# A change to a kernel

A Trainium2 kernel in Tile. Each change is traced through the code before it is run; then its result is given, and at the end why.

## The inputs

From the reference program:

~~~python
D_MODEL = 1024
BATCH = 1
SEQ = 512
DEPTH = 2
CHUNK = 64
N_META = 16
N_EVEN = (DEPTH + 1) // 2
N_ODD = DEPTH // 2
EPS = 1e-6
D_FF = 4 * D_MODEL
HG_HEADS = 4
HG_K = 128
HG_V = (D_MODEL // 2) // HG_HEADS
HG_KW = HG_HEADS * HG_K
HG_VW = HG_HEADS * HG_V
MLA_HEADS = 4
NOPE = 128
ROPE = 64
V_DIM = (D_MODEL // 2) // MLA_HEADS
QK_DIM = NOPE + ROPE
Q_RANK = 256
KV_RANK = 256
ROPE_THETA = 10000.0
Q_BLOCK = 128
IN_SPLITS = (HG_KW, 2 * HG_KW, 2 * HG_KW + HG_VW, 2 * HG_KW + 2 * HG_VW,
             2 * HG_KW + 2 * HG_VW + Q_RANK, 2 * HG_KW + 2 * HG_VW + Q_RANK + KV_RANK)
IN_COLS = 2 * HG_KW + 2 * HG_VW + Q_RANK + KV_RANK + ROPE
POOL_WINDOWS = (2, 4, 8, 16)
POOL_GROUPS = len(POOL_WINDOWS)
POOL_G = D_MODEL // POOL_GROUPS
DEPTH_2 = 1
A_HEADS = 8
A_HEAD_DIM = 64
A_WIDTH = A_HEADS * A_HEAD_DIM
IDX_HEADS = 8
IDX_DIM = 32
INDEX_TOPK = 256
SPARSE_Q_BLOCK = 64
N_BUCKETS = 32
MAX_DISTANCE = 128
B_HEADS = 4
B_KEY_DIM = 64
B_VAL_DIM = 128
GATE_RANK = 16
def setup_inputs(seed=0):
    out = dict(first_inputs(seed))
    for name, value in second_inputs(seed + 1).items():
        if name != "x":
            out[name + "_2"] = value
    return out
def setup_inputs(seed=0):
    import zlib
    import numpy as np
    out = dict(_drawn_inputs(seed))
    spreads = {}
    factors = {'hgrn_out_norm': 3.963,
     'mla_q_a_norm': 8.0,
     'mla_kv_a_norm': 6.273,
     'q_norm': 7.853,
     'k_norm': 8.0,
     'norm1_g_2': 4.542,
     'q_norm_g_2': 8.0,
     'k_norm_g_2': 8.0,
     'gla_gate_b_2': 3.396,
     'gla_out_norm_g_2': 6.771,
     'norm2_g_2': 5.343,
     'b_router_group_2': 8.0,
     'b_router_expert_2': 18.685}
    for name, (base, spread) in spreads.items():
        noise = np.random.default_rng([zlib.crc32(name.encode()), seed]).standard_normal(out[name].shape)
        drawn = base * np.exp(spread * noise) if base else spread * noise
        out[name] = __import__('jax').numpy.asarray(drawn.astype(out[name].dtype))
    for name, factor in factors.items():
        out[name] = (out[name] * factor).astype(out[name].dtype)
    return out
~~~

## The kernel

This version passes the check below. Parts that the changes do not touch are left out, as marked.

~~~python
from contextlib import ExitStack
import numpy as np
import concourse.bass as bass
import concourse.tile as tile
from concourse import mybir
F32 = mybir.dt.float32
F32R = mybir.dt.float32r
I32 = mybir.dt.int32
U8 = mybir.dt.uint8
AF = mybir.ActivationFunctionType
OP = mybir.AluOpType
AX = mybir.AxisListType
# ... lines 13 to 15 left out
NM = 16
# ... lines 17 to 33 left out
CAP = 64
EB = 4
# ... lines 36 to 90 left out
def _vec_layout():
    off = 0
    for name, n in (("mix0", 8), ("mlp0", 8), ("mix1", 8), ("mlp1", 8), ("norm1", 8), ("norm2", 8), ("pscale", 8),
                    ("lb", 4), ("hgain", 1), ("cqg", 2), ("ckvg", 2), ("qgn", 1), ("qgt", 1), ("kgn", 1), ("kgt", 1),
                    ("qa_g", 1), ("ka_g", 1), ("ggain", 1)):
        VEC[name] = (off, n)
        off += n
    return off
# ... lines 99 to 161 left out
class Ker:
# ... lines 163 to 218 left out
    def dense(self, hu, blks, xh, xl, n=T, acc=None, first=True, last=True):
# ... lines 220 to 232 left out
        for i, (b, x_h, x_l) in enumerate(zip(blks, xh, xl)):
# ... lines 234 to 282 left out
    def vec(self, name, j=0, rows=128):
        o, _ = VEC[name]
        return self.vecs[:rows, o + j:o + j + 1]
# ... lines 286 to 305 left out
        self.psum = E(ExitStack())
# ... lines 307 to 345 left out
    def rstd(self, ss, n, row=True, mid=lambda: None):
        nc = self.nc
        meta = n == T
        off = NM if meta else 0
        tt = ([(0, NM, 0)] if meta else []) + [(off + 128 * i, 128, 1 + i) for i in range(NT)]
# ... lines 351 to 374 left out
        nc.vector.tensor_copy(rb[:, off:off + 512], pr)
        if meta:
            pr2 = self.psb()
            nc.tensor.transpose(pr2[:, :128], y[:, 0:1].to_broadcast([128, 128]), self.ident)
            nc.vector.tensor_copy(rb[:, :NM], pr2[:, :NM])
        return rb[:, :n], y
    def xpair(self, n=T):
        return (self.p_x.tile([128, T], F32R, name="xh")[:, :n], self.p_x.tile([128, T], F32R, name="xl")[:, :n])
    def xsplit(self, h, gname, n=T, first=lambda k: None):
        nc = self.nc
        xh, xl = [], []
        for k in range(8):
            first(k)
            hi, lo = self.xpair(n)
            nc.scalar.activation(hi, h[k], AF.Copy, scale=self.vec(gname, k))
            nc.vector.scalar_tensor_tensor(lo, h[k], self.vec(gname, k), hi.bitcast(F32), op0=OP.mult, op1=OP.subtract)
            xh.append(hi)
            xl.append(lo)
        return xh, xl
    def rstd_rows(self, out, ps, dim):
        nc = self.nc
        nc.scalar.activation(out, ps, AF.Ln, scale=1.0 / dim, bias=self.epsb)
        nc.scalar.activation(out, out, AF.Exp, scale=-0.5)
    def ones_sum(self, pairs, n=T):
        nc = self.nc
        if n == T:
            pm = self.pm()
            for s in range(2):
                for i, (l, r) in enumerate(pairs):
                    nc.tensor.matmul(pm[:, s, :H2], l, r[:, s * H2:(s + 1) * H2], start=i == 0, stop=i == len(pairs) - 1)
            return pm[:, :, :H2]
        ps = self.psb()
        for i, (l, r) in enumerate(pairs):
            nc.tensor.matmul(ps, l, r, start=i == 0, stop=i == len(pairs) - 1)
        return ps
    def silu(self, z, out, tmp=None):
        nc = self.nc
        a = (tmp or self.tmp)(z.shape[-1])
        nc.vector.scalar_tensor_tensor(a, z, -1.0, z, op0=OP.mult, op1=OP.min)
        nc.scalar.activation(a, a, AF.Exp)
        nc.scalar.activation(a, a, AF.Ln, bias=1.0)
        nc.vector.scalar_tensor_tensor(a, z, 0.0, a, op0=OP.min, op1=OP.subtract)
        nc.scalar.activation(a, a, AF.Exp)
        nc.vector.tensor_mul(out, z, a)
    def to_tokens(self, src, dst, meta=True):
        nc = self.nc
        off = NM if meta else 0
        pt = self.psb()
        for j in range(NT):
            nc.tensor.transpose(pt[:, j * 128:(j + 1) * 128], src[:, off + j * 128:off + (j + 1) * 128], self.ident)
        nc.scalar.copy(dst[:, 0:4, :], pt.rearrange("p (a b) -> p a b", a=4))
        if meta:
            pt2 = self.psb()
            nc.tensor.transpose(pt2[:, :128], src[:, :128], self.ident)
            nc.gpsimd.memset(dst[:, 4, :], 0.0)
            nc.scalar.copy(dst[:NM, 4, :], pt2[:NM, :128])
    def level(self, i, b, c, k, q, n, off, tmp=None):
        nc = self.nc
        w = LEVELS[i]
        o = 0 if (off == 0 or w <= 8) else off
        x = (tmp or self.tmp)(n)
        def v(ap):
            return ap[:, o:].rearrange("p (n two b) -> p n two b", two=2, b=w)
        x4, b4, q4 = v(x), v(b), v(q)
        mid = b4[:, :, 0, w - 1:w].to_broadcast([128, (n - o) // (2 * w), w])
        if c is not None:
            nc.vector.tensor_add(x4[:, :, 0, :], v(c)[:, :, 0, :], mid)
        else:
            nc.vector.tensor_sub(x4[:, :, 0, :], mid, b4[:, :, 0, :])
        nc.vector.tensor_sub(x4[:, :, 1, :], b4[:, :, 1, :], mid)
        nc.scalar.activation(x[:, o:], x[:, o:], AF.Exp)
        if c is None:
            nc.vector.tensor_mul(x4[:, :, 0, :], x4[:, :, 0, :], v(k)[:, :, 0, :])
        nc.vector.tensor_mul(x4[:, :, 1, :], x4[:, :, 1, :], q4[:, :, 1, :])
        return x
    def second(self, ap, i):
        w = LEVELS[i]
        if len(ap.shape) == 2:
            return ap.rearrange("p (n two b) -> p n two b", two=2, b=w)[:, :, 1, :]
        return ap.rearrange("p j (n two b) -> p j n two b", two=2, b=w)[:, :, :, 1, :]
    def att_level(self, i, x, rows, off, ats):
        nc = self.nc
# ... lines 457 to 465 stand in the diff
            nc.vector.copy_predicated(self.second(at, i), m, pa[:, :256].rearrange("p (j n b) -> p j n b", j=4, b=w))
    def att_diag(self, k, q, rows, off, ats):
        nc = self.nc
        pas = [self.psb() for _ in rows]
        for j in range(NT):
            sl = slice(off + j * 128, off + (j + 1) * 128)
            for pa, r in zip(pas, rows):
                nc.tensor.matmul(pa[:, j * 128:(j + 1) * 128], k[r, sl], q[r, sl], start=True, stop=True)
        for pa, at in zip(pas, ats):
            nc.vector.tensor_mul(at, pa.rearrange("p (a b) -> p a b", a=4), self.ident[:, None, :].to_broadcast([128, 4, 128]))
    def layer0(self):
        nc, tc = self.nc, self.tc
        h = self.h
        w0 = []
        def first(k):
            nc.sync.dma_start(h[k], self.a["xT"][:, k, :])
            if k == 0:
                w0.append(self.hu(cols("w_in", 512), parts=2))
        xh, xl = self.xsplit(h, "mix0", first=first)
        nc.sync.dma_start(self.c128, self.a["c128"].rearrange("p (a b) -> p a b", a=4))
        self.rb2 = None
        self.o = h
        with ExitStack() as es:
            p1 = es.enter_context(tc.tile_pool(name="l0", bufs=1))
            lat, st, mla = {}, [{} for _ in range(4)], {}
            oh, ol = [None] * 8, [None] * 8
            items = {}
            for hd in range(4):
                for n, it in zip("FVQ", self.hgrn_proj(p1, hd, st[hd])):
                    items[n + str(hd)] = it
                items["G%d" % hd] = self.hgrn_gate(p1, hd, st[hd])
            for n, it in zip(("A0", "A1", "B0", "B1", "K0"), self.mla_latent(p1, lat)):
                items[n] = it
            items["F0"] = (lambda: w0[0],) + items["F0"][1:]
            def need(have, keys, t):
                turns = 0
                while not all(k in have for k in keys):
                    turns += 1
                    assert turns < 1000
                    yield
                yield from t()
            other = {"H": lambda i: need(st[i], ("kk", "q", "v"), lambda: self.hgrn_head(p1, i, st[i])),
                     "M": lambda i: need(mla, ("vt",),
                                       lambda: self.mla_tile(p1, mla, i) if i < 4 else self.mla_meta(p1, mla)),
                     "U": lambda i: need(lat, ("keys", "lat0", "lat1"), lambda: self.mla_up(p1, lat, mla)),
                     "W": lambda i: self.w_out1(oh, ol, range(4, 8), (4, 6)),
                     "X": lambda i: self.w_out1(oh, ol, range(4), (4, 6)),
                     "Y": lambda i: self.w_out1(oh, ol, range(8), (0, 2), False)}
            def thread(tokens):
                seq = []
                for t in tokens.split() + [None]:
                    if t in items:
                        seq.append(items[t])
                        continue
                    if seq:
                        yield from self.dense_seq(seq, xh, xl)
                        seq = []
                    if t:
                        yield from other[t[0]](int(t[1]))
            for n, ws in enumerate(WEAVES):
                if n == 1:
                    self.banks(2, 4)
                    msk = self.tmp(384).rearrange("p (a b) -> p a b", a=6)
                    nc.gpsimd.dma_start(msk, self.a["msk"])
                    nc.vector.tensor_copy(self.msk, msk)
                self.weave(*[(thread(th), m) for th, m in ws])
    def w_out1(self, oh, ol, ks, cs, split=True):
        nc = self.nc
        h = self.h
        n = len(ks)
        if split:
            for k in ks:
                oh[k], ol[k] = self.xpair()
                self.split(oh[k], ol[k], self.o[k])
                nc.sync.dma_start(h[k], self.a["xT"][:, k, :])
            yield
        for c in cs:
            w = self.hu([("w_out", k, (c + j) * 128) for j in range(2) for k in ks]) if n == 4 else None
            for j in range(2):
                if n == 8:
# ... lines 546 to 563 left out
        nc.scalar.activation(e, e, AF.Exp)
        nc.vector.reciprocal(r, e)
        nc.vector.tensor_mul(r, r, e)
        nc.vector.tensor_sub(self.lb, r, r)
        nc.vector.tensor_scalar(self.oml, self.lb, -1.0, 1.0, op0=OP.mult, op1=OP.add)
        nc.scalar.activation(self.loml, self.oml, AF.Ln)
    def hgrn_proj(self, p1, hd, st):
        nc = self.nc
        b8 = list(range(8))
        def forget(pm):
            if hd == 0:
                self.lower_bound(p1)
            zf = self.tmp()
            nc.vector.tensor_mul(self.v2(zf), pm, self.rows0())
            l1 = self.tmp()
            nc.vector.scalar_tensor_tensor(l1, zf, -1.0, zf, op0=OP.mult, op1=OP.min)
            nc.scalar.activation(l1, l1, AF.Exp)
            nc.scalar.activation(l1, l1, AF.Ln, bias=1.0)
            ls = self.tmp()
            nc.vector.scalar_tensor_tensor(ls, zf, 0.0, l1, op0=OP.min, op1=OP.subtract)
            lk = self.tmp()
            nc.vector.scalar_tensor_tensor(lk, zf, 0.0, l1, op0=OP.max, op1=OP.add)
            nc.vector.tensor_scalar(lk, lk, -1.0, self.loml[:, hd:hd + 1], op0=OP.mult, op1=OP.add)
            kk = p1.tile([128, T], F32, name="kk", bufs=2)
            nc.scalar.activation(kk, lk, AF.Exp)
            w = self.tmp()
            nc.vector.tensor_scalar(w, ls, -80.0, None, op0=OP.max)
            nc.scalar.activation(w, w, AF.Exp, scale=-1.0)
            nc.scalar.activation(w, w, AF.Ln, scale=self.lb[:, hd:hd + 1], bias=self.oml[:, hd:hd + 1])
            nc.vector.tensor_add(ls, ls, w)
            b = p1.tile([128, T], F32, name="b", bufs=2)
            nc.vector.tensor_tensor_scan(b, self.cmask, ls, 0.0, op0=OP.mult, op1=OP.add)
            c = p1.tile([128, T], F32, name="c", bufs=2)
            nc.vector.tensor_sub(c, lk, b)
            st.update(kk=kk, b=b, c=c)
        def query(pm):
            q = p1.tile([128, T], F32, name="q", bufs=2)
            zq = self.tmp()
            nc.vector.tensor_mul(self.v2(zq), pm, self.rows0())
            self.silu(zq, q)
            st["q"] = q
        def value(pm):
            zi = self.tmp()
            nc.vector.tensor_mul(self.v2(zi), pm, self.rows0())
            st["v"] = p1.tile([128, 5, 128], F32, name="v", bufs=2)
            return lambda: self.to_tokens(zi, st["v"])
        return [(cols("w_in", c + hd * 128), b8, f) for c, f in ((512, forget), (1024, value), (0, query))]
    def hgrn_gate(self, p1, hd, st):
        def gate(pm):
            zg = self.tmp()
            self.nc.vector.tensor_mul(self.v2(zg), pm, self.rows0())
            st["g"] = p1.tile([128, T], F32, name="g")
            self.silu(zg, st["g"])
        return cols("w_in", 1536 + hd * 128), list(range(8)), gate
    def hgrn_head(self, p1, hd, st):
        nc = self.nc
        kk, b, c, q, v = (st[n] for n in ("kk", "b", "c", "q", "v"))
        ks = self.tmp()
        e3 = ks[:, NM:].rearrange("p (c n) -> p c n", n=64)
        c3 = c[:, NM:].rearrange("p (c n) -> p c n", n=64)
        b3 = b[:, NM:].rearrange("p (c n) -> p c n", n=64)
        nc.vector.tensor_add(e3, c3, b3[:, :, 63:64].to_broadcast([128, 8, 64]))
        nc.vector.tensor_scalar(ks[:, :NM], c[:, :NM], b[:, NM - 1:NM], None, op0=OP.add)
        nc.scalar.activation(ks, ks, AF.Exp)
        dec = p1.tile([128, 8], F32, name="dec", bufs=2)
        nc.scalar.activation(dec, b3[:, :, 63], AF.Exp)
        at = p1.tile([128, 4, 128], F32, name="at")
        am = p1.tile([128, NM], F32, name="am")
        al = [slice(0, 128)]
        self.att_diag(kk, q, al, NM, [at])
        pa = self.psb()
        nc.tensor.matmul(pa[:, :NM], kk[:, :128], q[:, :NM], start=True, stop=True)
        nc.vector.tensor_mul(am, pa[:, :NM], self.ident[:, :NM])
        x = self.level(0, b, c, None, q, T, NM)
        yield
        kt = p1.tile([128, 5, 128], F32, name="kt")
        self.to_tokens(ks, kt)
        for i in range(6):
            nxt = self.level(i + 1, b, c, None, q, T, NM) if i < 5 else None
            yield
# ... lines 644 to 650 stand in the diff
            x = nxt
        qp = self.tmp()
        nc.scalar.activation(qp, b, AF.Exp)
        nc.vector.tensor_mul(qp, qp, q)
        yield
        ps = [self.psb() for _ in range(2)]
        new = [ps[ch % 2][:, ch // 2 * 128:(ch // 2 + 1) * 128] for ch in range(8)]
        nc.tensor.matmul(new[0], kt[:, 4, :], v[:, 4, :], start=True, stop=True, skip_group_check=True)
        for ch in range(1, 8):
            j, par = divmod(ch - 1, 2)
            r = slice(par * 64, par * 64 + 64)
            nc.tensor.matmul(new[ch], kt[r, j, :], v[r, j, :], start=True, stop=True, skip_group_check=True)
        sts = []
        for ch in range(8):
            s1 = p1.tile([128, 128], F32, name="st", bufs=8)
            if ch == 0:
                nc.vector.tensor_copy(s1, new[ch])
            else:
                nc.vector.scalar_tensor_tensor(s1, sts[-1], dec[:, ch - 1:ch], new[ch], op0=OP.mult, op1=OP.add)
            sts.append(s1)
            if ch % 2:
                yield
        yield
        po = self.psb()
        for ch in range(8):
            j, par = divmod(ch, 2)
            if par == 0:
                nc.tensor.matmul(po[:, j * 128:(j + 1) * 128], v[:, j, :], at[:, j, :], start=True, stop=False,
                                 skip_group_check=True)
            nc.tensor.matmul(po[:, ch * 64:(ch + 1) * 64], sts[ch], qp[:, NM + ch * 64:NM + (ch + 1) * 64], start=False,
                             stop=par == 1, skip_group_check=True)
        pom = self.psb()
        nc.tensor.matmul(pom[:, :NM], v[:, 4, :], am, start=True, stop=True)
        o = self.tmp()
        nc.scalar.copy(o[:, NM:], po)
        nc.scalar.copy(o[:, :NM], pom[:, :NM])
        sq = self.tmp()
        nc.scalar.activation(sq, o, AF.Square)
        yield
        yield
        pn = self.ones_sum([(self.ones, sq)])
        ro = self.tmp()
        self.rstd_rows(self.v2(ro), pn, 128)
        while "g" not in st:
            yield
        g = st["g"]
        nc.vector.scalar_tensor_tensor(g, o, self.vec("hgain"), g, op0=OP.mult, op1=OP.mult)
        nc.vector.tensor_mul(self.o[hd], g, ro)
        yield
    def mla_latent(self, p1, out):
        nc = self.nc
        b8 = list(range(8))
        rope = p1.tile([128, 2, T], F32, name="rope")
        zs, sqs = {}, {}
        lat = [([], []), ([], [])]
        def norm(which, gname):
            pn = self.ones_sum([(self.ones, sqs[which, 0]), (self.ones, sqs[which, 1])])
            r = self.tmp()
            self.rstd_rows(self.v2(r), pn, 256)
            for j in range(2):
                z = zs[which, j]
                nc.vector.scalar_tensor_tensor(z, z, self.vec(gname, j), r, op0=OP.mult, op1=OP.mult)
                hi = p1.tile([128, T], F32R, name=f"lh{which}{j}")
                lo = p1.tile([128, T], F32R, name=f"ll{which}{j}")
                self.split(hi, lo, z)
                lat[which][0].append(hi)
                lat[which][1].append(lo)
            out["lat%d" % which] = 1
        def latent(pm, which, j, gname):
            z = self.tmp()
            nc.vector.tensor_mul(self.v2(z), pm, self.rows0())
            sq = self.tmp()
            nc.scalar.activation(sq, z, AF.Square)
            zs[which, j], sqs[which, j] = z, sq
            if j == 1:
                return lambda: norm(which, gname)
        def keys(pm):
            nc.sync.dma_start(rope, self.a["rope"].rearrange("p (a b) -> p a b", a=2))
            kr = self.tmp()
            nc.vector.tensor_mul(self.v2(kr), pm, self.rows0())
# ... lines 731 to 751 left out
    def mla_up(self, p1, lt, out):
# ... lines 753 to 778 left out
        def q_nope(pm, h):
# ... lines 780 to 783 left out
            rows = slice(h % 2 * 64, h % 2 * 64 + 64)
            nc.vector.tensor_add(sn[rows], sn[rows], sqs[h // 2][rows])
# ... lines 786 to 798 left out
        def key(pm, h):
            rows = slice(h % 2 * 64, h % 2 * 64 + 64)
# ... lines 801 to 807 left out
            def norm():
# ... lines 809 to 812 left out
                nc.vector.tensor_mul(krr[h][rows], rk[rows], f[rows])
# ... lines 814 to 850 left out
    def mla_tile(self, p1, mla, i):
# ... lines 852 to 879 left out
        def values(h):
            ps, psm = ts.pop(h)
            hs = slice(h * 128, (h + 1) * 128)
            nc.tensor.matmul(po[:, hs], psm, vt[:, 4, hs], start=True, stop=False, skip_group_check=True)
            for j in range(i + 1):
                nc.tensor.matmul(po[:, hs], ps[:, j * 128:(j + 1) * 128], vt[:, j, hs], start=False, stop=j == i, skip_group_check=True)
# ... lines 886 to 905 left out
    def mla_meta(self, p1, mla):
# ... lines 907 to 911 left out
        for h in range(4):
# ... lines 913 to 924 left out
            nc.tensor.matmul(po[:, h * 128:(h + 1) * 128], pts, vt[:, 4, h * 128:(h + 1) * 128], start=True, stop=True,
                             skip_group_check=True)
        yield from self.mla_out(po, rsum, NM, 0)
    def mlp(self, h, layer, n, ready=lambda c: None, done=lambda c: None):
        nc, tc = self.nc, self.tc
        with ExitStack() as es:
            pa = es.enter_context(tc.tile_pool(name="mlp", bufs=12))
# ... lines 932 to 941 left out
            for g in range(4):
                ah, al = [], []
                for j in range(8):
# ... lines 945 to 955 left out
                    hi = pa.tile([128, T], F32R, name="ah")[:, :n]
                    lo = pa.tile([128, T], F32R, name="al")[:, :n]
# ... lines 958 to 1016 left out
    def pool_band(self, c):
# ... lines 1018 to 1021 left out
        nc.tensor.matmul(ps[:, :16], self.z[:NM, NT, cols], self.bm[:, g, :], start=True, stop=False, skip_group_check=True)
        for i in range(NT):
            n = min(144, S - i * 128)
            nc.tensor.matmul(ps[:, i * 128:i * 128 + n], self.z[:, i, cols], self.bands[i][:, g, :n], start=False, stop=i == NT - 1,
                             skip_group_check=True)
# ... lines 1027 to 1029 left out
    def run(self):
# ... lines 1031 to 1036 left out
        with self.tc.tile_pool(name="pool", bufs=1) as p:
# ... lines 1038 to 1068 left out
    def route_begin(self):
# ... lines 1070 to 1072 left out
        for t, name in zip(self.rc, ("w_r", "tri", "b_r", "rdesc")):
# ... lines 1074 to 1077 left out
        nc.tensor.matmul(self.lgp[:, :144], self.ident, zero, start=True, stop=False, skip_group_check=True)
# ... lines 1079 to 1081 left out
    def route_part(self, k, h):
# ... lines 1083 to 1088 left out
        for i in range(NT):
            gi = g[:, i * 128:(i + 1) * 128]
            nc.tensor.matmul(self.lgp[:, i * 36:(i + 1) * 36], gi, self.rc[0][:, k, :], start=False, stop=self.nr == 8,
                             skip_group_check=True)
# ... lines 1093 to 1095 left out
    def route(self, p, keep, mid):
# ... lines 1097 to 1122 left out
        nc.tensor.matmul(pr[:, :128], tri, a2, start=True, stop=False, skip_group_check=True)
        for j in range(1, NT):
            nc.tensor.matmul(pr[:, 32 * j:128], self.ones, a2[:, :128 - 32 * j], start=False, stop=j == NT - 1, skip_group_check=True)
# ... lines 1126 to 1177 left out
    def slots(self, pe, oh, gcol, e):
# ... lines 1179 to 1182 left out
        for b in range(n):
            for i in range(NT):
                nc.tensor.matmul(ps[:, b * 8:b * 8 + 6], oh[:, i, b * 128:(b + 1) * 128], gcol[:, i, e // 2 + b, :], start=i == 0,
                                 stop=i == NT - 1, skip_group_check=True)
# ... lines 1187 to 1192 left out
        for j in range(2):
            rows = slice(j * CAP, (j + 1) * CAP)
            V.tensor_add(g[rows], s[rows, :, 1 + j], s[rows, :, 3 + j])
# ... lines 1196 to 1199 left out
    def moe(self):
# ... lines 1201 to 1203 left out
        with ExitStack() as es:
            E = es.enter_context
            pk = E(tc.tile_pool(name="mk", bufs=1))
# ... lines 1207 to 1212 left out
            hh, xs = [], []
            for n in range(4):
# ... lines 1215 to 1217 left out
                if n < 2:
                    xs.append(pk.tile([128, 8, EB, 2, CAP], F32R, name=f"xg{n}"))
# ... lines 1220 to 1241 left out
            bufs = lambda e: (xs[e // EB % 2], hh[2 * (e % 2):][:2])
# ... lines 1243 to 1289 left out
            self.overflow(pe, cmax, rank, gall, xt, xs, hh, out)
# ... lines 1291 to 1298 left out
    def overflow(self, pe, cmax, rank, gall, xt, xs, hh, out):
        nc, tc = self.nc, self.tc
        cnt = nc.values_load(cmax[0:1, 0:1], min_val=0, max_val=S)
        with tc.If(cnt > CAP):
# ... lines 1303 to 1307 left out
            with tc.For_i(0, NEXP, 1) as e:
                with tc.For_i(CAP, S, CAP) as b:
                    oh, steps = self.gather(pe, rank[:, :, bass.ds(e, 1)], iota[:, bass.ds(b, CAP)], xt, xs[0])
                    list(steps)
                    hu = lambda j: self.hu(idx=e * 6 + j)
                    up = self.expert_hidden(0, self.expert_up(0, xs[0], 0, hu)), hh[:2], hu
# ... lines 1314 to 1345 left out
    def gather(self, pe, rank, iota, xt, x, lows=None):
# ... lines 1347 to 1354 left out
        def steps():
            for part, src in enumerate(xt):
                for k in range(0, 8, 2):
                    pg = self.psb()
                    for j in range(2):
                        sl = slice((k + j) % 4 * 128, (k + j) % 4 * 128 + 128)
                        for i in range(NT):
                            nc.tensor.matmul(pg[:, j * m:(j + 1) * m], src[2 * i + k // 4][:, sl], oh[:, i, :m], start=i == 0,
                                             stop=i == NT - 1, skip_group_check=True)
# ... lines 1364 to 1366 left out
    def expert_up(self, par, x, c, hu, mid=lambda: None):
        nc = self.nc
        pa = self.psb()
        for j in range(4):
# ... lines 1371 to 1373 left out
            for k in range(2):
                kk = 2 * j + k
                xk = x[:, kk, c].rearrange("p a b -> p (a b)")
                for n, v in enumerate(w):
                    nc.tensor.matmul(pa, xk, v[:, k], start=kk == 0 and n == 0, stop=kk == 7 and n == 1, skip_group_check=True)
        low = self.lows[par]
        nc.scalar.copy(low[CAP:], pa[CAP:])
        return pa, low
    def expert_hidden(self, par, up):
        nc = self.nc
        pa, low = up
        nc.tensor.matmul(pa, self.fold, low, start=False, stop=True, skip_group_check=True)
        hid = self.hids[par]
        nc.scalar.activation(hid[:CAP], pa[:CAP, :256], AF.Silu)
        nc.vector.tensor_mul(hid[:CAP], hid[:CAP], pa[:CAP, 256:])
        return hid
    def expert_turn(self, second, hid, hh, hu):
# ... lines 1391 to 1395 left out
        sl = slice(CAP, 2 * CAP) if second else slice(0, CAP)
# ... lines 1397 to 1569 left out
    def index_tile(self, i, index, iw, accs):
# ... lines 1571 to 1575 left out
        for h in range(8):
            qh, ql = index[1 + h // 4]
            rows = slice((h % 4) * 32, (h % 4) * 32 + 32)
            ps = self.psb()
            self.mm3(ps[:, :n], qh[rows, sl], ql[rows, sl], kh[rows, :n], kl[rows, :n], True, True)
# ... lines 1581 to 1655 left out
    def gla_heads(self, p, f, b, kq, vb, gate):
# ... lines 1657 to 1666 left out
        rows = [slice(0, 64), slice(64, 128)]
        self.att_diag(k, q, rows, 0, ats)
# ... lines 1669 to 1672 left out
        for i in range(6):
            nxt = self.level(i + 1, b, None, k, q, S, 0, self.gtmp) if i < 5 else None
            yield
            self.att_level(i, x, rows, 0, ats)
# ... lines 1677 to 1682 left out
        for c in range(7):
            j, par = divmod(c, 2)
            if c % 4 == 0:
                pks = [self.psb() for _ in range(2)]
                for d in range(c, min(c + 4, 7)):
                    r = rows[d % 2]
                    nc.tensor.matmul(pks[d % 2][:, d % 4 // 2 * 256:][:, :256], kt[r, d // 2, :], vb[r, d // 2, f * 256:(f + 1) * 256],
                                     start=True, stop=True, skip_group_check=True)
            pk = pks[par][:, c % 4 // 2 * 256:]
            s1 = p.tile([128, 128], F32, name="gst", bufs=8)
            for u in range(2):
                src = pk[rows[u], u * 128:(u + 1) * 128]
                if c == 0:
                    nc.vector.tensor_copy(s1[rows[u]], src)
                else:
                    nc.vector.scalar_tensor_tensor(s1[rows[u]], sts[c][rows[u]], dec[rows[u], c:c + 1], src, op0=OP.mult, op1=OP.add)
# ... lines 1699 to 1704 left out
        for par in range(2):
            h = 2 * f + par
            for j in range(NT):
                nc.tensor.matmul(pos[par][:, j * 128:(j + 1) * 128], vb[:, j, h * 128:(h + 1) * 128], ats[par][:, j, :],
                                 start=j == 0, stop=False, skip_group_check=True)
        for c in range(1, 8):
            for par in range(2):
                nc.tensor.matmul(pos[par][:, c * 64:(c + 1) * 64], sts[c][rows[par]], qp[rows[par], c * 64:(c + 1) * 64],
                                 start=False, stop=c == 7, skip_group_check=True)
# ... lines 1714 to 1761 left out
    def dsa_tile(self, p, i, qk, va, bias, accs):
# ... lines 1763 to 1770 left out
        def scores(h):
            pss = [self.psb() for _ in range(2)]
            for j in range(2):
                rows = slice(j * 64, j * 64 + 64)
                nc.tensor.matmul(pss[j][:, :n], qn[h // 2][rows, i * 128:(i + 1) * 128], kn[h // 2][rows, :n], start=True, stop=True)
# ... lines 1776 to 1793 left out
        def values(h):
            t = ts.pop(h)
            for j in range(i + 1):
                nc.tensor.matmul(po[:, h * 64:(h + 1) * 64], t[:, j * 128:(j + 1) * 128], va[:, j, h * 64:(h + 1) * 64],
                                 start=j == 0, stop=j == i, skip_group_check=True)
# ... lines 1799 to 1849 left out
~~~

## The check

Each version is built for the chip and then run in the instruction-level simulator with its race detector on. The run must end, and the outputs must be finite and agree with the reference within bounds. A version can fail by a data race, a semaphore race, a deadlock, NaN or inf, wrong values, a read of memory that it has not written, or a refusal by the build. The simulator fills memory that was never written with NaN and refuses most reads of bytes that still belong to an earlier tile. Tile gives a tile its slot at its first write; tiles of one tag take their slots in the order in which the code first writes them, while other ready work may be reordered; a deadlock over slots is found when the kernel is built.

## Change 1, to the kernel above

~~~diff
--- before.py
+++ after.py
@@ -457,9 +457,11 @@
         w = LEVELS[i]
         pas = [self.psb() for _ in rows]
         for j in range(NT):
-            for pa, r in zip(pas, rows):
-                xs = x[r, off + j * 128:off + (j + 1) * 128]
-                nc.tensor.matmul(pa[:, j * 64:(j + 1) * 64], xs, self.second(xs, i), start=True, stop=True)
+            for c in range(2):
+                for pa, r in zip(pas, rows):
+                    xs = x[r, off + j * 128 + c * 64:off + j * 128 + (c + 1) * 64]
+                    nc.tensor.matmul(pa[c * 64:(c + 1) * 64, j * 64 + c * 32:j * 64 + (c + 1) * 32], xs, self.second(xs, i), start=True,
+                                     stop=True, skip_group_check=True)
         nb = 64 // w
         m = self.msk[:, i, :].rearrange("p (n b) -> p n b", b=w)[:, None].to_broadcast([128, 4, nb, w])
         for pa, at in zip(pas, ats):
@@ -644,7 +646,7 @@
             self.att_level(i, x, al, NM, [at])
             if i < 4:
                 pa = self.psb()
-                nc.tensor.matmul(pa[:, :8], x[:, :128], self.second(x[:, :NM], i), start=True, stop=True)
+                nc.tensor.matmul(pa[:64, :8], x[:, :64], self.second(x[:, :NM], i), start=True, stop=True)
                 w = LEVELS[i]
                 nc.vector.copy_predicated(self.second(am[:NM], i), self.msk[:NM, i, :8].rearrange("p (n b) -> p n b", b=w),
                                           pa[:NM, :8].rearrange("p (n b) -> p n b", b=w))
~~~

### Trace

1. Hunks.
- Hunk 1, `att_level`: each 128×64 matmul is split into two, c = 0, 1. The stationary operand `xs` shrinks to 64 columns. The output is `pa[c*64:(c+1)*64, j*64+c*32 : j*64+(c+1)*32]`, in the same `psb` tiles, with `skip_group_check=True` added.
- Hunk 2, `hgrn_head`: the meta matmul output goes from `pa[:, :8]` to `pa[:64, :8]`, and its stationary operand from `x[:, :128]` to `x[:, :64]`.
- No pools, tags or semaphores change.

2. Shapes in hunk 1. The `i < 5` and `range(6)` loops give six levels. The mask view `nb = 64 // w` and the old `second(xs, i)` on 128 columns give 64 moving columns. With 64 columns, `(n two b)` needs 2w to divide 64. `LEVELS` is left out. `level` rearranges `ap[:, o:]` in the same way, the chunk is 64 wide, and `CHUNK = 64` with six levels fits w from 1 to 32. `second(xs, i)` then has 32 columns, which matches the 32-column output slice. M = 64 matches 64 output partitions. The shapes agree.

3. Legality. The outputs start at PSUM partition 0 or 64. The Trainium skill, "TensorE: Matmul & The Clock Gate", states that the column tile follows the output's start partition, at 0/32/64/96, so both starts are allowed. For `gla_heads`, `rows = [slice(0, 64), slice(64, 128)]` gives K = 64 at row 0 or 64, and each row tile has its own `pa` from `pas = [self.psb() for _ in rows]`. Two row tiles therefore never write one bank. Within one `pa`, c = 0 and c = 1 are different column tiles on disjoint partitions.

4. Accumulation flags. Every matmul has `start=True, stop=True`. The Trainium skill, "PSUM — Partial Sum Buffer", states that a first matmul clears the written-bits, not the data, over the bank and the quadrants it writes. Nothing accumulates here, so earlier blocks keep their values.

5. Coverage of `pa` by the writes, taken by hand.
- j=0, c=0: partitions 0–63, columns 0–31.
- j=0, c=1: partitions 64–127, columns 32–63.
- j=1, c=0: partitions 0–63, columns 64–95. j=1, c=1: partitions 64–127, columns 96–127.
- j=3, c=1: partitions 64–127, columns 224–255.
Never written in this tile: partitions 64–127 × columns j·64..j·64+31, and partitions 0–63 × columns j·64+32..j·64+63. That is half of the 128×256 region. The old code wrote all of it.

6. The reader. `nc.vector.copy_predicated(self.second(at, i), m, pa[:, :256].rearrange("p (j n b) -> p j n b", j=4, b=w))` is unchanged. Its source pattern names all 128 partitions × 256 columns, including the blocks listed in step 5. Does anything else write those bytes under this tile first? `pas` is made at the top of `att_level`, and between it and the read stand only the matmuls and the view `m`. `psb` itself is left out; its callers treat it as a fresh tile from a rotating pool. No printed line fills the off-diagonal blocks.

7. What those bytes hold. In `hgrn_head`, `att_diag` writes a full `psb` tile of 128 × 512, `to_tokens` writes `pt` in full, and many more `psb` tiles precede the first `att_level`. The bank given to `pa` has either been held by an earlier tile, whose bytes in the unwritten blocks are still that tile's, or was never written at those places. In both cases the source operand covers bytes this tile did not write. The simulator refuses most reads of bytes that still belong to an earlier tile.

8. Does the predicate rescue it? The mask for level i selects key/query pairs inside one 2w block, which lies within one 64 chunk, so the selected elements would fall in the diagonal blocks. The column order holds as well: second halves of tokens 0–63 are columns 0–31, and those of tokens 64–127 are columns 32–63. The contents of `msk` are left out. The selected values would be right, but the mask gates the write to `at`. The source access pattern is still read whole, so the suspicion stays open.

9. Hunk 2. `x[:, :64]` gives M = 64 into `pa[:64, :8]`. The reader takes `pa[:NM, :8]`, with NM = 16, which lies inside the written partitions. `x[:, :64]` is a subset of the old `x[:, :128]`, so no new bytes are read. This hunk is sound.

10. Weighing. The build should accept the matmuls (steps 2–4), and hunk 2 closes. The fault is the full-width source of `copy_predicated` over a PSUM tile that is now half written. It is met on every schedule, at the first `att_level` call (head 0, i = 0). NaN would reach `at` only if the mask selected an off-diagonal element, which ranks lower. The forecast is a refused read of PSUM bytes that this tile did not write.

Verdict before the run: it reads memory that it has not written, or goes out of bounds (chance of passing: 24 in 100).

### Result

The version read memory that it had not written, or went out of bounds.

~~~text
RuntimeError: Attempt to read data for psum tensor ps_966 (id: 23) accessed memory that's potentially conflicting with
  - ps_794 (line 295, 
~~~

## Trying a fix

Steps 5 to 7 and 10 found this fault: `ps_966` is likely the `pa` of `att_level`, and `ps_794` an earlier tile whose bytes remain in the unwritten blocks. The message is cut at line 295, likely `psb`. The full-width `copy_predicated` read must follow the written blocks.

~~~diff
--- before.py
+++ after.py
@@ -463,8 +463,11 @@
                     nc.tensor.matmul(pa[c * 64:(c + 1) * 64, j * 64 + c * 32:j * 64 + (c + 1) * 32], xs, self.second(xs, i), start=True,
                                      stop=True, skip_group_check=True)
-        nb = 64 // w
-        m = self.msk[:, i, :].rearrange("p (n b) -> p n b", b=w)[:, None].to_broadcast([128, 4, nb, w])
-        for pa, at in zip(pas, ats):
-            nc.vector.copy_predicated(self.second(at, i), m, pa[:, :256].rearrange("p (j n b) -> p j n b", j=4, b=w))
+        nb = 32 // w
+        for c in range(2):
+            s = slice(c * 64, (c + 1) * 64)
+            m = self.msk[s, i, c * 32:(c + 1) * 32].rearrange("p (n b) -> p n b", b=w)[:, None].to_broadcast([64, 4, nb, w])
+            for pa, at in zip(pas, ats):
+                src = pa[s, :256].rearrange("p (j c n b) -> p j c n b", j=4, c=2, b=w)[:, :, c]
+                nc.vector.copy_predicated(self.second(at[s, :, s], i), m, src)
     def att_diag(self, k, q, rows, off, ats):
         nc = self.nc
~~~

Each copy now names 64 partitions and, per `j`, the 32 columns that its own matmul wrote, so no stale byte is read. Mask, source and destination keep the shape 64 × 4 × `32 // w` × `w`. The mask should select nothing outside the diagonal chunks, so `at` keeps its values. The main risk is the destination pattern: `j` and `n` no longer merge, leaving three free dimensions, which the build may treat differently. A pass is likely. Chance of passing: 84 in 100.

The patched version passed the check.

The run confirms that copies limited to the written blocks pass with correct values; it was not run on a chip. The patch cures the fault and keeps both hunks' smaller matmuls. It gives up the single full-width copy: each `at` now takes two per call. The try's claim about the mask rests on the left-out contents of `msk`. The meta hunk was not tested alone, and the printed code shows no other reader to mend.

## Why change 1 failed

The check states the rule that decides the case: most reads of bytes that still belong to an earlier tile are refused. It names no exception for bytes that a mask would discard. Before the change, each matmul wrote 128 partitions × 64 columns, so the four of them covered the whole `pa[:, :256]` source.

On a chip (not run), likely only the checker objects. The Trainium skill, "PSUM — Partial Sum Buffer", says bytes a matmul does not write keep their old data and stay readable. Cross-chunk pairs go through `sts` and `qp`, so the unprinted `msk` likely selects none of those bytes.

The trace in hindsight. Steps 5 and 6 decided it and hold: a half-written `pa` and a full-width read. The failing run settles the doubt of step 8, since the mask did not excuse the read. The patched version keeps the split matmuls and the `pa[:64, :8]` matmul, which supports steps 3 and 9 for the build and simulator. Its correct values also support the diagonal placement in step 8, though the contents of `msk` are left out. Step 2 inferred the left-out `LEVELS`, and steps 6 and 7 rested on the left-out `psb`. In step 10, "on every schedule" and "head 0, i = 0" are likely, but the message does not name the call.

To carry over. When a change narrows what is written of a tile, compare the union of the written partitions × columns with the full source pattern of each of its readers. A predicated copy still reads its whole PSUM source in the simulator.
